# A change to a kernel

A Trainium2 kernel in Tile for eight cores. Each change is traced through the code before it is run; then its result is given, and at the end why.

## The inputs

From the reference program:

~~~python
D_MODEL = 1024
BATCH = 1
SEQ = 1024
DEPTH = 1
GRID_W = 64
CTX_LEN = 256
D_MIX = D_MODEL
D_CONV = D_MIX // 2
CONV_HEADS = 8
CONV_HEAD_DIM = D_CONV // CONV_HEADS
D_CONV_H = (CONV_HEADS // 2) * CONV_HEAD_DIM
D_SSM = D_MIX - D_CONV
SSM_GROUP = 16
SSM_GROUPS = D_SSM // SSM_GROUP
SSM_STATE = 64
D_IN = 3 * D_CONV + D_SSM
D_FF = 2816
N_MOD = 9
EPS = 1e-6
DT_MIN = 1e-3
DT_MAX = 1e-1
kernel_name = "hymba_style_conv_s5_macaron_dit_block"
_drawn_inputs = setup_float32
def setup_float32(seed: int = 0) -> dict:
    key = jax.random.key(0)
    ks = iter(jax.random.split(key, 40))
    f32 = jnp.float32
    def nrm(shape, scale):
        return scale * jax.random.normal(next(ks), shape, f32)
    def gain(shape):
        return 1.0 + nrm(shape, 0.05)
    L = DEPTH
    G, P, H = SSM_GROUPS, SSM_STATE, SSM_GROUP
    return {
        'x': nrm((BATCH, SEQ, D_MODEL), 1.0),
        'c': nrm((BATCH, D_MODEL), 1.0),
        'ctx': nrm((BATCH, CTX_LEN, D_MODEL), 1.0),
        'c_ctx': nrm((D_MODEL,), 1.0),
        'w_ada': nrm((L, D_MODEL, N_MOD * D_MODEL), 0.5 * D_MODEL ** -0.5),
        'b_ada': nrm((L, N_MOD * D_MODEL), 0.02),
        'ffn1_g_pre': gain((L, D_MODEL)),
        'ffn1_g_post': gain((L, D_MODEL)),
        'ffn1_w_gu': nrm((L, D_MODEL, 2 * D_FF), D_MODEL ** -0.5),
        'ffn1_w_down': nrm((L, D_FF, D_MODEL), D_FF ** -0.5),
        'mix_g_pre': gain((L, D_MODEL)),
        'mix_g_post': gain((L, D_MODEL)),
        'w_in': nrm((L, D_MODEL, D_IN), D_MODEL ** -0.5),
        'conv_w': nrm((L, 3, D_CONV), 3 ** -0.5),
        'ssm_lam_re': -0.5 + nrm((L, 2, G, P), 0.01),
        'ssm_lam_im': math.pi * jnp.arange(P, dtype=f32) + nrm((L, 2, G, P), 0.01),
        'ssm_log_dt': jax.random.uniform(next(ks), (L, 2, G), f32, math.log(DT_MIN), math.log(DT_MAX)),
        'ssm_b_re': nrm((L, 2, G, P, H), H ** -0.5),
        'ssm_b_im': nrm((L, 2, G, P, H), H ** -0.5),
        'ssm_c_re': nrm((L, 2, G, H, P), 0.5),
        'ssm_c_im': nrm((L, 2, G, H, P), 0.5),
        'ssm_d': nrm((L, D_SSM), 0.5),
        'w_glu': nrm((L, D_SSM, D_SSM), D_SSM ** -0.5),
        'b_glu': nrm((L, D_SSM), 0.02),
        'w_out': nrm((L, D_MIX, D_MODEL), D_MIX ** -0.5),
        'ffn2_g_pre': gain((L, D_MODEL)),
        'ffn2_g_post': gain((L, D_MODEL)),
        'ffn2_w_gu': nrm((L, D_MODEL, 2 * D_FF), D_MODEL ** -0.5),
        'ffn2_w_down': nrm((L, D_FF, D_MODEL), D_FF ** -0.5),
    }
def setup_float32(seed=0):
    import zlib
    import numpy as np
    out = dict(_drawn_inputs(seed))
    spreads = {}
    factors = {'ctx': 173.64,
     'c_ctx': 41.032,
     'ffn1_g_pre': 4.784,
     'ffn1_g_post': 6.721,
     'mix_g_post': 3.53,
     'ssm_lam_re': 200.0,
     'b_glu': 55.137,
     'ffn2_g_pre': 5.712,
     'ffn2_g_post': 7.574,
     'w_glu': 2.683,
     'ssm_lam_im': 3.648,
     'ssm_log_dt': 4.189,
     'ssm_b_re': 4.015,
     'ssm_b_im': 3.853,
     'ssm_c_re': 4.018,
     'ssm_c_im': 4.025}
    for name, (base, spread) in spreads.items():
        noise = np.random.default_rng([zlib.crc32(name.encode()), seed]).standard_normal(out[name].shape)
        drawn = base * np.exp(spread * noise) if base else spread * noise
        out[name] = jnp.asarray(drawn.astype(out[name].dtype))
    for name, factor in factors.items():
        out[name] = (out[name] * factor).astype(out[name].dtype)
    return out
def setup_inputs():
    return {k: jnp.asarray(v).astype(jnp.bfloat16) for k, v in setup_float32(0).items()}
~~~

## The kernel

This version passes the check below. Parts that the changes do not touch are left out, as marked.

~~~python
import math
import concourse.bass as bass
from concourse import mybir
from concourse.libnrt import CoreAddress, get_dma_mask_from_physical, logical_to_physical_core_id
from concourse.replica_groups import get_hbm_peer
BF = mybir.dt.bfloat16
F32 = mybir.dt.float32
I32 = mybir.dt.int32
AF = mybir.ActivationFunctionType
ALU = mybir.AluOpType
POOL = mybir.EngineType.Pool
P = 128
GROUPS = [list(range(8))]
EPS = 1e-6
MAGIC = 12582912.0
TWO_PI = 2.0 * math.pi
SIN_SCALE = TWO_PI * (1.0 - 3e-7)
NX, NC = 128, 32
NT = NX + NC
FG = [(0, 2), (2, 5), (5, 8), (8, 11)]
def input_shard_spec():
    c8 = ("core_a", "core_b", "hbm")
# ... lines 23 to 37 left out
class Kernel:
    def __init__(self, tc, ins, outs, pool, psum):
        self.tc, self.nc, self.ins, self.out = tc, tc.nc, ins, outs[0]
        self.pool, self.psum = pool, psum
        self.flip = 0
    def sb(self, shape, dtype, name, tag=None, bufs=1):
        if tag is None:
            return self.pool.tile(shape, dtype, name=name)
        return self.pool.tile(shape, dtype, name=name, tag=tag, bufs=bufs)
    def ps(self, shape, dtype, tag):
        return self.psum.tile(shape, dtype, name="ps_" + tag, tag=tag)
    def exchange(self, out, src, kind, pattern):
        with self.tc.collective(replica_groups=GROUPS, shared_outs=[out], sems=1) as cc:
            inc = cc.remote_dma_broadcast_einops(out, src, remote_sem=cc.sems[0], **{kind: pattern})
            cc.wait_inc(cc.sems[0], inc, acquire=[out])
    def to_peer(self, pairs, stream):
        tc = self.tc
        with tc.collective(replica_groups=GROUPS, shared_outs=[o for o, _ in pairs], sems=len(pairs), stream=stream) as cc:
            for arm in tc.SwitchCoreId([POOL], n=128):
                peer = get_hbm_peer(arm.pa)
                for (o, src), sem in zip(pairs, cc.sems):
                    cc.remote_dma(o, src, remote_sem=sem, pid=peer.peer_pid, routing_id=peer.peer_routing_id, dma_engine_mask=peer.peer_dma_mask)
            for (o, _), sem in zip(pairs, cc.sems):
                cc.wait_inc(sem, 16, acquire=[o])
    def rsqrt(self, v, shape, name, out=None):
        nc = self.nc
        y = self.sb(shape, F32, name + "_y")[:]
        t = self.sb(shape, F32, name + "_t")[:]
        nc.vector.tensor_scalar(out=y.bitcast(I32), in0=v.bitcast(I32), scalar1=1, scalar2=None, op0=ALU.arith_shift_right)
        nc.vector.tensor_scalar(out=y.bitcast(I32), in0=y.bitcast(I32), scalar1=-1.0, scalar2=float(0x5F3759DF), op0=ALU.mult, op1=ALU.add)
        for _ in range(2):
            nc.vector.scalar_tensor_tensor(out=t, in0=y, scalar=-0.5, in1=y, op0=ALU.mult, op1=ALU.mult)
            nc.vector.tensor_tensor(out=t, in0=t, in1=v, op=ALU.mult)
            nc.vector.scalar_tensor_tensor(out=y, in0=t, scalar=1.5, in1=y, op0=ALU.add, op1=ALU.mult)
        return y
    def evac(self, out, in_):
        self.flip ^= 1
        if self.flip:
            self.nc.scalar.copy(out=out, in_=in_)
        else:
            self.nc.vector.tensor_copy(out=out, in_=in_)
    def rms_scale(self, out, sums):
        t = self.sb(list(out.shape), F32, "rms", "rms", 2)[:]
        self.nc.scalar.activation(out=t, in_=sums, func=AF.Sqrt, scale=1.0 / 1024.0, bias=self.eps[:])
        with self.nc.allow_low_precision(reason="the scale multiplies bf16 activations"):
            self.nc.vector.reciprocal(out=out, in_=t)
    def preload(self, func, after):
        t = self.sb([1, 1], F32, "preload", "preload", 2)
        self.nc.scalar.activation(out=t[:], in_=after, func=func, scale=0.0, bias=self.eps[0:1, :])
    def hold(self, tile_elem, after, engine=None):
        if after is not None:
            (engine or self.nc.gpsimd).tensor_copy(out=tile_elem, in_=after)
    def load_gu(self, name, h, i, after=None, engine=None):
        src = self.ins[name][0].rearrange("(k p) c -> p k c", p=P)
        a, b = FG[i]
        w = self.sb([P, 8, 2, 128 * (b - a)], BF, name + str(i), "gu%d" % i)
        self.hold(w[0:1, 0, 0, 0:1], after, engine)
        for j in range(2):
            self.nc.sync.dma_start(out=w[:, :, j, :], in_=src[:, :, bass.ds(h * 1408 + (j * 2816 + a * 128), 128 * (b - a))])
        return w
    def load_down(self, name):
        return [self.load_down_part(name, i) for i in range(2)]
    def load_down_part(self, name, i, after=None):
        src = self.ins[name][0].rearrange("(f p) c -> p f c", p=P)
        a, b = ((0, 6), (6, 11))[i]
        w = self.sb([P, b - a, 1024], BF, name + str(i), "wd%d" % i)
        self.hold(w[0:1, 0, 0:1], after)
        self.nc.sync.dma_start(out=w[:], in_=src[:, a:b, :])
        return w
# ... lines 107 to 109 left out
        def mm(p, i, f, gu, k, j):
            cs = slice((f - FG[i][0]) * 128, (f - FG[i][0]) * 128 + 128)
            nc.tensor.matmul(p[:], lhsT=wgu[i][:, k, gu, cs], rhs=rhs(k, j), start=k == 0, stop=k == 7)
        def finish(pg, pu, f, cols):
            m = cols.stop - cols.start
            sg = self.sb([P, 2 * NT], BF, "ffn_sg", "ffn_sg", 2)
            nc.scalar.activation(out=sg[:, 0:m], in_=pg[:], func=AF.Silu)
            nc.vector.tensor_tensor(out=act[:, f, cols], in0=sg[:, 0:m], in1=pu[:], op=ALU.mult)
        work = [(0, None, 0)] + [(0, f, 1) for f in range(*FG[0])] + [(i, f, None) for i in (1, 2, 3) for f in range(*FG[i])]
        for step, (i, f, j) in enumerate(work):
# ... lines 120 to 139 left out
    def down_t(self, act, cols, wd, j, tag="y"):
        py = self.ps([P, 2, cols.stop - cols.start], F32, tag)
        for i in range(2):
            d = 2 * j + i
            for f in range(11):
                w = wd[0][:, f] if f < 6 else wd[1][:, f - 6]
                self.nc.tensor.matmul(py[:, i, :], lhsT=w[:, d * 128 : (d + 1) * 128], rhs=act[:, f, cols], start=f == 0, stop=f == 10)
        return py
    def down(self, act, cols, wd, half, plus=None):
        py = self.ps([P, 512], F32, "y")
        for f in range(11):
            w = wd[0][:, f] if f < 6 else wd[1][:, f - 6]
            self.nc.tensor.matmul(py[:], lhsT=act[:, f, cols], rhs=w[:, half * 512 : half * 512 + 512], start=f == 0, stop=f == 10 and not plus)
        if plus:
            self.nc.tensor.matmul(py[:], lhsT=plus[0][:], rhs=plus[1], start=False, stop=True)
        return py
    def spread(self, col, name, tag):
        bc = self.sb([P, 8, P], BF, name, tag)
        self.nc.gpsimd.tensor_copy(out=bc[:], in_=col.unsqueeze(2).to_broadcast([P, 8, P]))
        return bc
    def row_sums(self, bc, ident, tag):
        halves = []
        for half in range(2):
            ps = self.ps([P, 4, P], F32, tag)
            for k in range(4):
                self.nc.tensor.matmul(ps[:, k, :], lhsT=bc[:, 4 * half + k, :], rhs=ident, start=True, stop=True)
            halves.append(ps)
        return halves
    def row_of(self, halves, name):
        o = self.sb([P, 1024], BF, name)
        for half, ps in enumerate(halves):
            self.nc.scalar.copy(out=o[:, 512 * half : 512 * half + 512], in_=ps[:].rearrange("p k d -> p (k d)"))
        return o
    def keep_warm(self, rhs, n):
        p = self.ps([P, rhs.shape[-1]], F32, "g")
        for i in range(n):
            self.nc.tensor.matmul(p[:], lhsT=self.ones[:], rhs=rhs, start=True, stop=True)
    def build(self):
        tc, nc, ins, sb = self.tc, self.nc, self.ins, self.sb
        V = nc.vector
# ... lines 180 to 182 left out
        ident = sb([P, P], BF, "ident")
        nc.gpsimd.memset(ident[:], 0.0)
        nc.gpsimd.affine_select(out=ident[:], in_=ident[:], pattern=[[-1, P]], base=0, channel_multiplier=1, compare_op=ALU.not_equal, fill=1.0)
        self.ident = ident[:]
# ... lines 187 to 190 left out
        self.eps = sb([P, 1], F32, "eps")
# ... lines 192 to 227 left out
        def load_rest():
            wgu1.extend(self.load_gu("ffn1_w_gu", hf, i) for i in (2, 3))
            for i, r in enumerate(("re", "im")):
                for d in range(2):
                    nc.sync.dma_start(out=braw[i][64 * d : 64 * d + 64, :, :], in_=ins["ssm_b_" + r][0, d].rearrange("g p h -> p g h"))
                nc.sync.dma_start(out=craw[i][:], in_=ins["ssm_c_" + r][0].rearrange("d g h p -> (g h) d p"))
            for g in (1, 2):
                nc.sync.dma_start(out=wada[:, g], in_=wa[:, :, bass.ds(pid * 384 + g * 3072, 384)])
            return self.load_down("ffn1_w_down")
        def ada_matmuls(g):
            pa = self.ps([P, 3, 2], F32, "m")
            for i in range(3):
                for k in range(8):
                    nc.tensor.matmul(pa[:, i, :], lhsT=wada[:, g, k, i * 128 : (i + 1) * 128], rhs=cs[:, k, :], start=k == 0, stop=k == 7)
            return pa
        def ada_send(pas):
            n = 6 * len(pas)
            ma = sb([P, n], F32, "ma%d" % n)
            for i, pa in enumerate(pas):
                V.tensor_copy(out=ma[:, 6 * i : 6 * i + 6], in_=pa[:].rearrange("p i w -> p (i w)"))
            mr = sb([P, 8, n], F32, "mr%d" % n)
            self.exchange(mr[:], ma[:], "repeat", "R p f -> S p R f")
            return mr
        def finish_ada(g, mr, i=0):
            md[g] = sb([P, 24, 2], F32, "md%d" % g)
            V.tensor_tensor(out=md[g][:].rearrange("p (r i) w -> p r i w", i=3), in0=mr[:, :, 6 * i : 6 * i + 6].rearrange("p r (i w) -> p r i w", w=2), in1=vT[:, g * 24 : g * 24 + 24].rearrange("p (r i) -> p r i", i=3).unsqueeze(3).to_broadcast([P, 8, 3, 2]), op=ALU.add)
        def pre_mods(g, w):
            gs = sb([P, 8], F32, "gs%d%d" % (g, w))
            V.scalar_tensor_tensor(out=gs[:], in0=md[g][:, 8:16, w], scalar=1.0, in1=gcols[2 * g], op0=ALU.add, op1=ALU.mult)
            sh = sb([P, 8], F32, "sh%d%d" % (g, w))
            V.tensor_copy(out=sh[:], in_=md[g][:, 0:8, w])
            return gs, sh
        def post_mods(g, w, scale):
            gp = sb([P, 8], F32, "gp%d%d" % (g, w))
            V.scalar_tensor_tensor(out=gp[:], in0=md[g][:, 16:24, w], scalar=scale, in1=gcols[2 * g + 1], op0=ALU.mult, op1=ALU.mult)
            return gp
        with tc.manual_schedule(engines={mybir.EngineType.PE, mybir.EngineType.DVE, mybir.EngineType.Activation, POOL}):
# ... lines 265 to 296 left out
            XT = sb([P, 8, 2, NT], BF, "XT", "XT")
            def transpose8(src, n, sink, tags="mm", warm=0):
                for half in range(2):
                    pt = self.ps([P, 4, P], BF, tags[half])
                    for k in range(4):
                        kk = half * 4 + k
                        nc.tensor.transpose(pt[:, k, 0:n], src[0:n, kk * 128 : (kk + 1) * 128], ident[0:n, 0:n])
                    if warm:
                        self.keep_warm(self.ones[:], warm)
                    sink(slice(half * 4, half * 4 + 4), pt)
# ... lines 307 to 315 left out
                def sink(k, p):
                    copy = nc.scalar.copy if eng[k.start // 4] == "a" else V.tensor_copy
                    if i < 2:
                        copy(out=XT[:, k, i, NC:NT], in_=p[:])
                    else:
                        copy(out=XT[:, k, :, 0:NC], in_=p[:, :, 0:64].rearrange("p k (j t) -> p k j t", j=2))
# ... lines 322 to 335 left out
            def load_win(sec, slot, after=None):
                w = sb([P, 6144 if slot else 4096], BF, "win%d" % sec, "gu%d" % slot)
                self.hold(w[0:1, 0:1], after)
                win[sec] = w[:, 0:4096].rearrange("p (k c) -> p k c", k=8)
                nc.sync.dma_start(out=win[sec], in_=wi[:, :, sec * 512 : sec * 512 + 512])
                return w
            xT = sb([P, 8, NT], BF, "xT")
            gp0, late = [], []
            def small_vectors():
                pt = self.ps([P, 60], BF, "m")
                nc.tensor.transpose(pt[:], st2[0:60, :], ident[0:60, 0:60])
                V.tensor_copy(out=s2T[:], in_=pt[:])
# ... lines 348 to 352 left out
            GP = sb([P, 8, NT], BF, "GP")
# ... lines 354 to 370 left out
            def load_wins():
                load_win(3, 0)
                for sec in (1, 2):
                    load_win(sec, sec, late[0][0:1, 0, 0:1])
            then[7].append(load_wins)
            then[10].insert(0, modulations)
            act = self.gate_up(lambda k, j: XT[:, k].rearrange("p j t -> p (j t)") if j is None else XT[:, k, j], NT, wgu1, then)
            (GS, SH), shs, (gs2x, sh2x) = mv["t"], mv["shs"], mv["2"]
            selB, selT = self.selB, self.selT
            snd1 = sb([P, 8, NT], BF, "snd1", "own")
            for j in range(4):
                py = self.down_t(act, slice(NT, 2 * NT), wd1, j)
                nc.scalar.copy(out=snd1[:, 2 * j : 2 * j + 2, :], in_=py[:])
                if j == 0:
                    transpose8(xo, 128, lambda k, p: self.evac(xT[:, k, NC:NT], p[:]))
                elif j == 1:
                    transpose8(cc, 32, lambda k, p: self.evac(xT[:, k, 0:NC], p[:, :, 0:32]))
                    bcs = [self.spread(g[:], n, t) for g, n, t in zip(mv["gp"], ("gp1bc", "gp2bc"), ("row_bc", "xo"))]
                part()
            for _ in params:
                pass
            rc1 = sb([P, 8, NT], BF, "rc1", "rc")
            xg = sb([P, 8, NT], BF, "xg", "y")
            nc.gpsimd.tensor_tensor(out=xg[:], in0=xT[:], in1=GS[:], op=ALU.mult)
            self.to_peer([(rc1[:], snd1[:])], "f1")
            sqx = sb([P, 8, NT], BF, "sqx", "h")
            nc.scalar.activation(out=sqx[:], in_=xT[:], func=AF.Square)
            w = load_win(0, 3, rc1[0:1, 0, 0:1])
            wglu = w[:, 4096:6144].rearrange("p (k c) -> p k c", k=4)
            nc.sync.dma_start(out=wglu, in_=ins["w_glu"][0].rearrange("(k p) c -> p k c", p=P))
            y1, sqy, sqz, xz = (sb([P, 8, NT], BF, n, "A", 4) for n in ("y1", "sqy", "sqz", "xz"))
            z = sb([P, 8, NT], BF, "z", "r_z")
            zg = sb([P, 8, NT], BF, "zg", "n_pr")
            R = sb([P, 2, 2, 80], BF, "R")
            dg = sb([80, 2, 80], BF, "dgr", "dgr", 2)
            sm = sb([80, 2, 8], F32, "sm")
            TH = (slice(0, 80), slice(80, 160))
            stp = [self.ps([P, 4], F32, "m") for _ in TH]
            bcp = [None, None]
            twos = sb([P, 1], BF, "twos")
            V.memset(twos[:], 2.0)
            def sums(t, col, src, ks):
                for k in ks:
                    nc.tensor.matmul(stp[t][0:80, col : col + 1], lhsT=src[:, k, TH[t]], rhs=twos[:] if col == 1 else self.ones[:, 0:1], start=k == 0, stop=k == 7)
            def all_sums(t):
                for col, src in enumerate((sqy, xz, sqz)):
                    sums(t, col, src, range(8))
            def finish_y(t, j, py):
                k, c = slice(2 * j, 2 * j + 2), TH[t]
                E = V if t and j == 3 else nc.gpsimd
                V.tensor_tensor(out=y1[:, k, c], in0=rc1[:, k, c], in1=py[:], op=ALU.add)
                nc.scalar.activation(out=sqy[:, k, c], in_=y1[:, k, c], func=AF.Square)
                V.tensor_tensor(out=z[:, k, c], in0=y1[:, k, c], in1=GP[:, k, c], op=ALU.mult)
                nc.scalar.activation(out=sqz[:, k, c], in_=z[:, k, c], func=AF.Square)
                V.tensor_tensor(out=xz[:, k, c], in0=z[:, k, c], in1=xT[:, k, c], op=ALU.mult)
                E.tensor_tensor(out=zg[:, k, c], in0=z[:, k, c], in1=GS[:, k, c], op=ALU.mult)
            def inv_sqrt(t, i, src):
                q = sm[:, t, 2 + i : 3 + i]
                if i == 0:
                    V.tensor_copy(out=sm[:, t, 4:7], in_=stp[t][0:80, 1:4])
                nc.scalar.activation(out=q, in_=src, func=AF.Sqrt, scale=1.0 / 1024.0, bias=self.eps[0:80])
                V.reciprocal(out=sm[:, t, i : i + 1], in_=q)
                d = sb([80, 80], BF, "dgr", "dgr", 2)
                V.tensor_scalar(out=d[:], in0=ident[0:80, 0:80], scalar1=sm[:, t, i : i + 1], scalar2=None, op0=ALU.mult)
                return d
            def spread_scale(t, i, d):
                if i == 0:
                    bcp[t] = self.ps([P, 2, 80], F32, "g")
                nc.tensor.matmul(bcp[t][:, i, :], lhsT=self.ones[0:80, :], rhs=d[:], start=True, stop=True)
                nc.scalar.copy(out=R[:, t, i, :], in_=bcp[t][:, i, :])
            def second_sum(t):
                V.tensor_scalar(out=sm[:, t, 7:8], in0=sm[:, t, 5:6], scalar1=sm[:, t, 0:1], scalar2=sm[:, t, 4:5], op0=ALU.mult, op1=ALU.add)
                V.tensor_scalar(out=sm[:, t, 7:8], in0=sm[:, t, 7:8], scalar1=sm[:, t, 0:1], scalar2=sm[:, t, 6:7], op0=ALU.mult, op1=ALU.add)
                return sm[:, t, 7:8]
            def bc(t, i, n):
                return R[:, t, i].unsqueeze(1).to_broadcast([P, n, 80])
            def scaled_residual(t, j):
                k, c = slice(4 * j, 4 * j + 4), TH[t]
                V.tensor_tensor(out=zg[:, k, c], in0=zg[:, k, c], in1=bc(t, 0, 4), op=ALU.mult)
                V.tensor_tensor(out=zg[:, k, c], in0=zg[:, k, c], in1=xg[:, k, c], op=ALU.add)
            def down_own(t, j):
                return self.down_t(act, TH[t], wd1, j, "yu"[j % 2])
            def project_u(pu, t, js):
                for i in js:
                    for k in range(8):
                        nc.tensor.matmul(pu[:, i, :], lhsT=win[3][:, k, 128 * i : 128 * i + 128], rhs=zg[:, k, TH[t]], start=k == 0, stop=k == 7)
            sndu = sb([P, 8, NT // 2], BF, "sndu", "snd", 2)
            def split_u(t, pu):
                tmp = sb([P, 4, 80], BF, "utmp", "rot", 8)
                V.tensor_tensor(out=tmp[:], in0=pu[:], in1=bc(t, 1, 4), op=ALU.mult)
                for b in range(2):
                    for q in range(2):
                        (nc.gpsimd if b and q else V).tensor_tensor(out=sndu[64 * q : 64 * q + 64, b::2, 40 * t : 40 * t + 40], in0=tmp[64 * b : 64 * b + 64, :, q::2], in1=ush[64 * b : 64 * b + 64, :, 40 * t : 40 * t + 40], op=ALU.add)
            py = [down_own(0, j) for j in range(3)]
            pu3 = self.ps([P, 4, 2], F32, "g")
            for i in range(4):
                for k in range(8):
                    nc.tensor.matmul(pu3[:, i, :], lhsT=win[3][:, k, 128 * i : 128 * i + 128], rhs=shs[:, k, :], start=k == 0, stop=k == 7)
            ushc = sb([P, 4, 2], BF, "ushc")
            nc.scalar.copy(out=ushc[:], in_=pu3[:])
            for t in range(2):
                sums(t, 3, sqx, range(8))
            finish_y(0, 0, py[0])
            py.append(down_own(0, 3))
            for j in range(1, 4):
                finish_y(0, j, py[j])
            ush = sb([P, 4, 80], BF, "ush")
            nc.gpsimd.tensor_copy(out=ush[:, :, 0:16], in_=ushc[:, :, 0:1].to_broadcast([P, 4, 16]))
            nc.gpsimd.tensor_copy(out=ush[:, :, 16:80], in_=ushc[:, :, 1:2].to_broadcast([P, 4, 64]))
            p1 = down_own(1, 0)
            all_sums(0)
            d = inv_sqrt(0, 0, stp[0][0:80, 0:1])
            finish_y(1, 0, p1)
            p1 = down_own(1, 1)
            spread_scale(0, 0, d)
            total = second_sum(0)
            finish_y(1, 1, p1)
            d = inv_sqrt(0, 1, total)
            p1 = down_own(1, 2)
            spread_scale(0, 1, d)
            scaled_residual(0, 0)
            finish_y(1, 2, p1)
            p1 = down_own(1, 3)
            scaled_residual(0, 1)
            finish_y(1, 3, p1)
            x1 = xT
            def residual(t, c):
                nc.gpsimd.tensor_tensor(out=z[:, :, c], in0=z[:, :, c], in1=R[:, t, 0, c.start - 80 * t :].unsqueeze(1).to_broadcast([P, 8, c.stop - c.start]), op=ALU.mult)
                nc.gpsimd.tensor_tensor(out=x1[:, :, c], in0=x1[:, :, c], in1=z[:, :, c], op=ALU.add)
            pu = [self.ps([P, 4, 80], F32, "y") for _ in TH]
            all_sums(1)
            project_u(pu[0], 0, (0, 1))
            d = inv_sqrt(1, 0, stp[1][0:80, 0:1])
            spread_scale(1, 0, d)
            project_u(pu[0], 0, (2, 3))
            total = second_sum(1)
            scaled_residual(1, 0)
            d = inv_sqrt(1, 1, total)
            scaled_residual(1, 1)
            pm = self.within_chunk(0)
            spread_scale(1, 1, d)
            residual(0, slice(NC, 80))
            split_u(0, pu[0])
            project_u(pu[1], 1, range(4))
            split_u(1, pu[1])
            self.chunk_matrix(pm, 0)
            wd2 = [self.load_down_part("ffn2_w_down", 0)]
            rcvu = sb([P, 8, NT // 2], BF, "rcvu", "rcv", 1)
            self.exchange(rcvu[:], sndu[:], "rearrange", "R p S f -> S p R f")
            residual(1, slice(80, NT))
            pm = self.within_chunk(1)
            self.chunk_matrix(pm, 1)
            gp1row = self.row_of(self.row_sums(bcs[0], ident[:], "u"), "gp1row")
            h = sb([P, 8, NT], BF, "h")
            for t, c in ((0, slice(NC, 80)), (1, slice(80, NT))):
                V.tensor_tensor(out=h[:, :, c], in0=zg[:, :, c], in1=R[:, t, 1, c.start - 80 * t :].unsqueeze(1).to_broadcast([P, 8, c.stop - c.start]), op=ALU.mult)
                V.tensor_tensor(out=h[:, :, c], in0=h[:, :, c], in1=SH[:, :, c], op=ALU.add)
            def w_in_conv(sec, name, tag="y"):
                pc = self.ps([P, 4, NX], F32, tag)
                for a in range(4):
                    for k in range(8):
                        c0 = a * 128
                        nc.tensor.matmul(pc[:, a, :], lhsT=win[sec][:, k, c0 : c0 + 128], rhs=h[:, k, NC:NT], start=k == 0, stop=k == 7)
                o = sb([P, 4, NX], BF, name, "rc" if name == "vv" else name, 1)
                nc.scalar.copy(out=o[:], in_=pc[:])
                return o
            wout = sb([P, 8, 1024], BF, "wout", "wada")
# ... lines 538 to 542 left out
            for j in range(2):
# ... lines 544 to 547 left out
                pr = pu[:].rearrange("p i (r c) -> p i r c", c=20)
                g = slice(2 * j, 2 * j + 2)
                nc.scalar.copy(out=Uf[:, g, 0:32].rearrange("p i (r c) -> p i r c", c=4), in_=pr[:, :, :, 0:4])
                V.tensor_copy(out=Uf[:, g, 32:160].rearrange("p i (r c) -> p i r c", c=16), in_=pr[:, :, :, 4:20])
            vs = [self.state_inputs(Uf, j) for j in range(2)]
# ... lines 553 to 559 left out
            gs1 = [self.scan(t01, 1, 0), self.scan(t11, 1, 1)]
            st1 = self.unrotate(gs1, 1, V)
            sndc = sb([64, 8, NX], BF, "sndc", "snd", 2)
            for b in range(2):
                sl = slice(64 * b, 64 * b + 64)
                V.tensor_tensor(out=sndc[:, b::2, :], in0=cg[sl], in1=vv[sl], op=ALU.mult)
            rcvc = sb([64, 18, 64], BF, "rcvc")
            nc.gpsimd.memset(rcvc[:, 0:18:17], 0.0)
            self.exchange(rcvc[:, 1:17].rearrange("p (r a) t -> p r (a t)", r=8), sndc[:], "rearrange", "R p S f -> S p R f")
            x1t = sb([P, 1024], BF, "x1t", "own")
            for half in range(2):
                pt = self.ps([P, 4, P], BF, "m")
                for k in range(4):
                    nc.tensor.transpose(pt[:, k, :], x1[:, 4 * half + k, NC:NT], ident[:])
                nc.scalar.copy(out=x1t[:, 512 * half : 512 * half + 512], in_=pt[:].rearrange("p k d -> p (k d)"))
            bg = w_in_conv(0, "bg", "m")
            yg = sb([P, 4, 128], BF, "ge_y")
            self.readout(Uf, st0, yg, 0)
            self.readout(Uf, st1, yg, 1)
            sndy = sb([P, 8, NX // 2], BF, "sndy", "snd", 2)
            sy = sndy[:].rearrange("p s (c t) -> p t (s c)", t=4)
            for th in range(2):
                pt = self.ps([P, 2, 128], F32, "u")
                for t in range(2):
                    for g in range(4):
                        nc.tensor.matmul(pt[:, t, :], lhsT=selT[:, 2 * th + t, g].rearrange("p q c -> p (q c)"), rhs=yg[:, g, :], start=g == 0, stop=g == 3)
                (V.tensor_copy if th else nc.scalar.copy)(out=sy[:, 2 * th : 2 * th + 2, :], in_=pt[:])
            rcvy = sb([P, 8, NX // 2], BF, "rcvy", "rcv", 1)
            self.exchange(rcvy[:], sndy[:], "rearrange", "R p S f -> S p R f")
            mixr = sb([P, 8, NX], BF, "mixr", "mix", 2)
            mixv = sb([P, 8, NX], BF, "mixv", "mix", 2)
            bgl = sb([P, 4], F32, "bgl")
            V.tensor_scalar(out=bgl[:], in0=s2T[:, 16:20], scalar1=0.5, scalar2=None, op0=ALU.mult)
            sndv = sb([64, 8, NX], BF, "sndv", "snd", 2)
            dg = self.dg
            for half in range(2):
                pc = self.ps([64, 8, 64], F32, "g")
                r0 = 1 + 8 * half
                nc.tensor.matmul(pc[:], lhsT=dg[:, 0, :], rhs=rcvc[:, r0 : r0 + 8, :], start=True, stop=False)
                nc.tensor.matmul(pc[:, :, 1:64], lhsT=dg[:, 1, :], rhs=rcvc[:, r0 : r0 + 8, 0:63], start=False, stop=False)
                nc.tensor.matmul(pc[:, :, 0:63], lhsT=dg[:, 2, :], rhs=rcvc[:, r0 : r0 + 8, 1:64], start=False, stop=False)
                nc.tensor.matmul(pc[:], lhsT=dg[:, 3, :], rhs=rcvc[:, r0 - 1 : r0 + 7, :], start=False, stop=False)
                nc.tensor.matmul(pc[:], lhsT=dg[:, 4, :], rhs=rcvc[:, r0 + 1 : r0 + 9, :], start=False, stop=True)
                if half == 1:
                    for q in range(2):
                        for b in range(2):
                            (nc.scalar.copy if b else V.tensor_copy)(out=mixr[64 * b : 64 * b + 64, 4:8, 64 * q : 64 * q + 64], in_=rcvy[64 * q : 64 * q + 64, b::2])
                (V.tensor_copy if half else nc.scalar.copy)(out=sndv[:, 4 * half : 4 * half + 4, :], in_=pc[:].rearrange("p (s a) t -> p s (a t)", a=2))
            rcvv = sb([64, 8, NX], BF, "rcvv")
            self.exchange(rcvv[:], sndv[:], "rearrange", "R p S f -> S p R f")
            wgu2.append(self.load_gu("ffn2_w_gu", hf, 1, rcvv[0:1, 0, 0:1]))
            wd2.append(self.load_down_part("ffn2_w_down", 1, rcvv[0:1, 0, 0:1]))
            po = [self.ps([P, 256], F32, t) for t in "yymm"]
            sg = sb([P, 4, P], BF, "sig", "A", 4)
            for m in range(4):
                pz = self.ps([P, P], F32, ("g", "u")[m % 2])
                for k in range(4):
                    nc.tensor.matmul(pz[:], lhsT=wglu[:, k, m * 128 : (m + 1) * 128], rhs=mixr[:, 4 + k, :], start=k == 0, stop=k == 3)
                nc.scalar.activation(out=sg[:, m, :], in_=pz[:], func=AF.Tanh, bias=bgl[:, m : m + 1])
                V.scalar_tensor_tensor(out=mixv[:, 4 + m].rearrange("p (t q) -> p q t", q=2), in0=sg[:, m].rearrange("p (q t) -> p q t", q=2), scalar=1.0, in1=mixr[:, 4 + m].rearrange("p (q t) -> p q t", q=2), op0=ALU.add, op1=ALU.mult)
            for b in range(2):
                V.tensor_copy(out=mixr[64 * b : 64 * b + 64, 0:4], in_=rcvv[:, b::2])
            V.tensor_tensor(out=mixv[:, 0:4, :], in0=mixr[:, 0:4, :], in1=bg[:], op=ALU.mult)
            self.preload(AF.Sqrt, sg[0:1, 3, 0:1])
            tiny = [sb([P, 1], F32, "m2_t%d" % i)[:] for i in range(8)]
            x1sq = sb([P, 1024], BF, "x1sq", "A", 4)
# ... lines 626 to 637 left out
            def x1z(a, b):
                c = slice(256 * a, 256 * b)
                V.scalar_tensor_tensor(out=junk()[:, 0 : 256 * (b - a)], in0=z[:, c], scalar=2.0, in1=x1t[:, c], op0=ALU.mult, op1=ALU.mult, accum_out=st[:, 1, a : a + 1])
            def zz(a, b):
                nc.scalar.activation(out=junk()[:, 0 : 256 * (b - a)], in_=z[:, 256 * a : 256 * b], func=AF.Square, accum_out=st[:, 2, a : a + 1])
            def yy(i):
                nc.scalar.activation(out=junk()[:, 0:256], in_=po[i][:], func=AF.Square, accum_out=st[:, 0, i : i + 1])
            def scaled(i):
                V.tensor_tensor(out=z[:, qs[i]], in0=po[i][:], in1=gp1row[:, qs[i]], op=ALU.mult)
# ... lines 647 to 694 left out
        for half in range(2):
# ... lines 696 to 735 left out
    def ssm_decay(self, vT, pdt):
        nc, sb = self.nc, self.sb
        G = nc.gpsimd
# ... lines 739 to 751 left out
    def ssm_params(self, ident, vT, s2T, braw, craw):
        nc, sb = self.nc, self.sb
        V = nc.vector
        def tt(o, a, b, op):
            V.tensor_tensor(out=o, in0=a, in1=b, op=op)
        def ts(o, a, s1, s2, o0, o1):
            V.tensor_scalar(out=o, in0=a, scalar1=s1, scalar2=s2, op0=o0, op1=o1) if s2 is not None else V.tensor_scalar(out=o, in0=a, scalar1=s1, scalar2=None, op0=o0)
# ... lines 759 to 767 left out
        self.skip = sb([P, 4, P], BF, "skip")
        for g in range(4):
            nc.gpsimd.tensor_scalar(out=self.skip[:, g, :], in0=ident[:], scalar1=s2T[:, 24 + g : 25 + g], scalar2=None, op0=ALU.mult)
        dg = self.dg = sb([64, 5, 64], BF, "dg")
        cw = sb([64, 5], F32, "cw")
        mh = s2T[0:64, 23:24]
        V.tensor_copy(out=cw[:, 0:1], in_=s2T[0:64, 21:22])
        V.tensor_scalar(out=cw[:, 1:3], in0=s2T[0:64, 20:23:2], scalar1=mh, scalar2=None, op0=ALU.mult)
        V.tensor_tensor(out=cw[:, 3:5], in0=s2T[0:64, 20:23:2], in1=cw[:, 1:3], op=ALU.subtract)
# ... lines 777 to 781 left out
        a, b, mag = self.a, self.b, self.mag
        def frac(dst, src, add, scratch=None):
            t = scratch if scratch is not None else sb(list(dst.shape), F32, "fr%d" % self.nfr, "fr%d" % dst.shape[-1], 1)
            self.nfr += 1
            if add:
                ts(dst, src, add, None, ALU.add, None)
            elif dst is not src:
                V.tensor_copy(out=dst, in_=src)
            ts(t[:], dst, MAGIC, None, ALU.add, None)
            ts(t[:], t[:], MAGIC, None, ALU.subtract, None)
            tt(dst, dst, t[:], ALU.subtract)
# ... lines 793 to 817 left out
        self.Z = sb([P, 4, 240], BF, "Zr"), sb([P, 4, 240], BF, "Zi")
        W = self.W = [sb([P, 4, 17, 16], BF, "W%d" % i) for i in range(2)]
# ... lines 820 to 822 left out
        V.tensor_copy(out=p8[:], in_=fs[:, :, 10])
# ... lines 824 to 838 left out
        V.scalar_tensor_tensor(out=t0[:], in0=mag[:, :, 9], scalar=1.0, in1=tanh_a[:], op0=ALU.add, op1=ALU.mult)
        tt(t0[:], t0[:], cs[:, :, 9], ALU.mult)
        V.scalar_tensor_tensor(out=t1[:], in0=sh2[:], scalar=-2.0, in1=sh2[:], op0=ALU.mult, op1=ALU.mult)
        tt(re1[:], t0[:], t1[:], ALU.add)
        V.tensor_copy(out=im1[:], in_=Li[:, :, 9])
# ... lines 844 to 847 left out
        V.reciprocal(out=den[:], in_=den[:])
# ... lines 849 to 867 left out
        C = []
# ... lines 869 to 874 left out
        def products(lre, lim, x, y, nm):
            bl = lambda t: t.unsqueeze(3).to_broadcast([P, 4, 9, 16])
            bx = lambda t: t[:].unsqueeze(2).to_broadcast([P, 4, 9, 16])
            q = [sb([P, 4, 9, 16], F32, "cm_%s%d" % (nm, i), "A", 4) for i in range(4)]
            for i, (l, v) in enumerate(((lre, x), (lim, y), (lim, x), (lre, y))):
                if i == 2 and nm == "c":
                    yield
                V.tensor_tensor(out=q[i][:], in0=bl(l), in1=bx(v), op=ALU.mult)
            return q
        yield
        F, B = slice(0, 64), slice(64, 128)
# ... lines 886 to 888 left out
        for i in range(2):
            bl = sb([P, 4, 9, 16], BF, "BQ%d" % i, ("rcv", "cg")[i])
            V.tensor_tensor(out=bl[:], in0=q[2 * i][:], in1=q[2 * i + 1][:], op=ALU.add if i else ALU.subtract)
            bls.append(bl)
        for z, src in zip(self.Z, (Br, Bi)):
            nc.gpsimd.tensor_copy(out=z[:, :, 112:128], in_=src[:])
        yield
        yield
        self.BL = []
        for i, bl in enumerate(bls):
            pt = self.ps([P, 2, 4, P], BF, "m")
            o = sb([P, 4, P], BF, "BLT%d" % i)
            for d in range(2):
                for g in range(4):
                    nc.tensor.transpose(pt[:, d, g, :], bl[:, g, 1 - d : 9 - d].rearrange("p s h -> p (s h)"), ident[:])
            for d in range(2):
                nc.scalar.copy(out=o[:, :, 64 * d : 64 * d + 64], in_=pt[:, d, :, 64 * d : 64 * d + 64])
            self.BL.append(o)
            yield
        q = yield from products(Lr[:, :, 0:9], Li[:, :, 0:9], C[0], C[1], "c")
        yield
        fl = lambda t: t.rearrange("p g n h -> p g (n h)")
        for r, o in ((F, 8), (B, 0)):
            V.tensor_tensor(out=W[0][r, :, o : o + 9], in0=q[0][r], in1=q[1][r], op=ALU.subtract)
            V.scalar_tensor_tensor(out=fl(W[1][r, :, o : o + 9]), in0=fl(q[2][r]), scalar=-1.0, in1=fl(q[3][r]), op0=ALU.mult, op1=ALU.subtract)
        self.W = W
        yield
    def within_chunk(self, half):
        Zr, Zi = self.Z
        pm = self.ps([P, 2, P], F32, "g")
        for gg in range(2):
            g = 2 * half + gg
            for s in range(8):
                for i, (z, w) in enumerate(((Zr, self.W[0]), (Zi, self.W[1]))):
                    self.nc.tensor.matmul(pm[:, gg, :], lhsT=z[:, g, 112 - 16 * s : 240 - 16 * s], rhs=w[:, g, 8 - s : 16 - s, :].rearrange("p t h -> p (t h)"), start=s == 0 and i == 0, stop=False)
            self.nc.tensor.matmul(pm[:, gg, :], lhsT=self.ident, rhs=self.skip[:, g, :], start=False, stop=True)
        return pm
    def chunk_matrix(self, pm, half):
        if half == 0:
            self.M = self.sb([P, 4, P], BF, "Mx")
        self.nc.scalar.copy(out=self.M[:, 2 * half : 2 * half + 2, :], in_=pm[:])
    def state_inputs(self, Uf, j):
        nc, sb = self.nc, self.sb
        v = []
        for i, tag in enumerate(("g", "u")):
            p = self.ps([P, 2, 160], F32, tag)
            for gg in range(2):
                g = 2 * j + gg
                nc.tensor.matmul(p[0:64, gg, :], lhsT=self.BL[i][:, g, 0:64], rhs=Uf[:, g, :], start=True, stop=True)
                for c in (slice(0, 32), slice(32, 160)):
                    nc.tensor.matmul(p[64:128, gg, c], lhsT=self.BL[i][:, g, 64:128], rhs=Uf[:, g, c][:, ::-1], start=True, stop=True)
            o = sb([P, 2, 160], BF, "v%d%d" % (i, j))
            nc.scalar.copy(out=o[:], in_=p[:])
            v.append(o)
        return v
    def rotate(self, v, j, i, E):
        gs = slice(2 * j, 2 * j + 2)
        ta, tb = (self.sb([P, 2, 160], BF, "rot%d%d%s" % (i, j, n), "rot", 8) for n in "ab")
        E.tensor_tensor(out=ta[:], in0=v[i][:], in1=self.cosT[:, gs], op=ALU.mult)
        E.tensor_tensor(out=tb[:], in0=v[1 - i][:], in1=(self.nsinT if i else self.sinT)[:, gs], op=ALU.mult)
        E.tensor_tensor(out=ta[:], in0=ta[:], in1=tb[:], op=ALU.add)
        return ta
    def scan(self, t, j, i):
        g = self.sb([P, 2, 160], BF, "gs%d%d" % (i, j))
        fl = lambda x: x.rearrange("p g n -> p (g n)")
        self.nc.vector.tensor_tensor_scan(out=fl(g[:]), data0=fl(self.rho[:, 2 * j : 2 * j + 2]), data1=fl(t[:]), initial=0.0, op0=ALU.mult, op1=ALU.add)
        return g
    def unrotate(self, gs, j, E):
        p = self.sb([P, 4, 2, 128], BF, "prd%d" % j, ("n_pr", "r_z")[j])
        gr, gi = (g[:, :, 31:159] for g in gs)
        co, si, ns = (t[:, 2 * j : 2 * j + 2, 31:159] for t in (self.cosT, self.sinT, self.nsinT))
        for i, (a, b) in enumerate(((gr, co), (gi, ns), (gr, si), (gi, co))):
            E.tensor_tensor(out=p[:, i], in0=a, in1=b, op=ALU.mult)
        return p
    def readout(self, Uf, st, yg, j):
        nc = self.nc
        py = self.ps([P, 2, 128], F32, "y")
        for gg in range(2):
            g = 2 * j + gg
            nc.tensor.matmul(py[:, gg, :], lhsT=self.M[:, g, :], rhs=Uf[:, g, 32:160], start=True, stop=False)
            for i in range(4):
                w = self.W[i // 2]
                nc.tensor.matmul(py[:, gg, :], lhsT=w[:, g, 9:17].rearrange("p t h -> p (t h)"), rhs=st[:, i, gg, :], start=False, stop=False)
                nc.tensor.matmul(py[:, gg, :], lhsT=w[:, g, 0:8].rearrange("p t h -> p (t h)"), rhs=st[:, i, gg, ::-1], start=False, stop=i == 3)
        nc.scalar.activation(out=yg[:, 2 * j : 2 * j + 2, :], in_=py[:], func=AF.Gelu_apprx_tanh)
def kernel(tc, ins, outs):
    with tc.tile_pool(name="sb", bufs=1) as pool, tc.tile_pool(name="ps", bufs=2, space=bass.MemoryType.PSUM) as psum:
        with tc.manual_schedule(engines={mybir.EngineType.SP}):
            Kernel(tc, ins, outs, pool, psum).build()
~~~

## The check

Each version is built for the chip and then run in the instruction-level simulator with its race detector on. The run must end, and the outputs must be finite and agree with the reference within bounds. A version can fail by a data race, a semaphore race, a deadlock, NaN or inf, wrong values, a read of memory that it has not written, or a refusal by the build. The simulator fills memory that was never written with NaN and refuses most reads of bytes that still belong to an earlier tile. Tile gives a tile its slot at its first write; tiles of one tag take their slots in the order in which the code first writes them, while other ready work may be reordered; a deadlock over slots is found when the kernel is built.

## Change 1, to the kernel above

~~~diff
--- before.py
+++ after.py
@@ -402,7 +402,6 @@
             z = sb([P, 8, NT], BF, "z", "r_z")
             zg = sb([P, 8, NT], BF, "zg", "n_pr")
             R = sb([P, 2, 2, 80], BF, "R")
-            dg = sb([80, 2, 80], BF, "dgr", "dgr", 2)
             sm = sb([80, 2, 8], F32, "sm")
             TH = (slice(0, 80), slice(80, 160))
             stp = [self.ps([P, 4], F32, "m") for _ in TH]
@@ -424,12 +423,14 @@
                 nc.scalar.activation(out=sqz[:, k, c], in_=z[:, k, c], func=AF.Square)
                 V.tensor_tensor(out=xz[:, k, c], in0=z[:, k, c], in1=xT[:, k, c], op=ALU.mult)
                 E.tensor_tensor(out=zg[:, k, c], in0=z[:, k, c], in1=GS[:, k, c], op=ALU.mult)
-            def inv_sqrt(t, i, src):
-                q = sm[:, t, 2 + i : 3 + i]
-                if i == 0:
-                    V.tensor_copy(out=sm[:, t, 4:7], in_=stp[t][0:80, 1:4])
-                nc.scalar.activation(out=q, in_=src, func=AF.Sqrt, scale=1.0 / 1024.0, bias=self.eps[0:80])
-                V.reciprocal(out=sm[:, t, i : i + 1], in_=q)
+            def inv_sqrt(t, i, src, step):
+                if step == 0:
+                    q = sm[:, t, 2 + i : 3 + i]
+                    nc.scalar.activation(out=q, in_=src, func=AF.Sqrt, scale=1.0 / 1024.0, bias=self.eps[0:80])
+                    if i == 0:
+                        V.tensor_copy(out=sm[:, t, 4:7], in_=stp[t][0:80, 1:4])
+                    return q
+                V.reciprocal(out=sm[:, t, i : i + 1], in_=src)
                 d = sb([80, 80], BF, "dgr", "dgr", 2)
                 V.tensor_scalar(out=d[:], in0=ident[0:80, 0:80], scalar1=sm[:, t, i : i + 1], scalar2=None, op0=ALU.mult)
                 return d
@@ -461,55 +462,60 @@
                 for b in range(2):
                     for q in range(2):
                         (nc.gpsimd if b and q else V).tensor_tensor(out=sndu[64 * q : 64 * q + 64, b::2, 40 * t : 40 * t + 40], in0=tmp[64 * b : 64 * b + 64, :, q::2], in1=ush[64 * b : 64 * b + 64, :, 40 * t : 40 * t + 40], op=ALU.add)
-            py = [down_own(0, j) for j in range(3)]
+            py = [down_own(0, j) for j in range(4)]
+            for j in range(4):
+                finish_y(0, j, py[j])
+            p1 = down_own(1, 0)
             pu3 = self.ps([P, 4, 2], F32, "g")
             for i in range(4):
                 for k in range(8):
                     nc.tensor.matmul(pu3[:, i, :], lhsT=win[3][:, k, 128 * i : 128 * i + 128], rhs=shs[:, k, :], start=k == 0, stop=k == 7)
             ushc = sb([P, 4, 2], BF, "ushc")
             nc.scalar.copy(out=ushc[:], in_=pu3[:])
-            for t in range(2):
-                sums(t, 3, sqx, range(8))
-            finish_y(0, 0, py[0])
-            py.append(down_own(0, 3))
-            for j in range(1, 4):
-                finish_y(0, j, py[j])
             ush = sb([P, 4, 80], BF, "ush")
             nc.gpsimd.tensor_copy(out=ush[:, :, 0:16], in_=ushc[:, :, 0:1].to_broadcast([P, 4, 16]))
             nc.gpsimd.tensor_copy(out=ush[:, :, 16:80], in_=ushc[:, :, 1:2].to_broadcast([P, 4, 64]))
-            p1 = down_own(1, 0)
-            all_sums(0)
-            d = inv_sqrt(0, 0, stp[0][0:80, 0:1])
+            sums(0, 3, sqx, range(8))
             finish_y(1, 0, p1)
             p1 = down_own(1, 1)
+            all_sums(0)
+            d = inv_sqrt(0, 0, stp[0][0:80, 0:1], 0)
+            finish_y(1, 1, p1)
+            p1 = down_own(1, 2)
+            sums(1, 3, sqx, range(8))
+            d = inv_sqrt(0, 0, d, 1)
+            finish_y(1, 2, p1)
+            p1 = down_own(1, 3)
             spread_scale(0, 0, d)
             total = second_sum(0)
-            finish_y(1, 1, p1)
-            d = inv_sqrt(0, 1, total)
-            p1 = down_own(1, 2)
-            spread_scale(0, 1, d)
-            scaled_residual(0, 0)
-            finish_y(1, 2, p1)
-            p1 = down_own(1, 3)
-            scaled_residual(0, 1)
             finish_y(1, 3, p1)
             x1 = xT
             def residual(t, c):
                 nc.gpsimd.tensor_tensor(out=z[:, :, c], in0=z[:, :, c], in1=R[:, t, 0, c.start - 80 * t :].unsqueeze(1).to_broadcast([P, 8, c.stop - c.start]), op=ALU.mult)
                 nc.gpsimd.tensor_tensor(out=x1[:, :, c], in0=x1[:, :, c], in1=z[:, :, c], op=ALU.add)
             pu = [self.ps([P, 4, 80], F32, "y") for _ in TH]
+            pm = self.ps([P, 2, P], F32, "u")
+            self.within_chunk(pm, 0)
+            d0 = inv_sqrt(0, 1, total, 0)
             all_sums(1)
+            scaled_residual(0, 0)
+            d1 = inv_sqrt(1, 0, stp[1][0:80, 0:1], 0)
+            scaled_residual(0, 1)
+            d1 = inv_sqrt(1, 0, d1, 1)
+            total = second_sum(1)
+            d0 = inv_sqrt(0, 1, d0, 1)
+            residual(0, slice(NC, 80))
             project_u(pu[0], 0, (0, 1))
-            d = inv_sqrt(1, 0, stp[1][0:80, 0:1])
-            spread_scale(1, 0, d)
+            spread_scale(1, 0, d1)
+            spread_scale(0, 1, d0)
             project_u(pu[0], 0, (2, 3))
-            total = second_sum(1)
+            self.within_chunk(pm, 1)
+            d1 = inv_sqrt(1, 1, total, 0)
             scaled_residual(1, 0)
-            d = inv_sqrt(1, 1, total)
+            d1 = inv_sqrt(1, 1, d1, 1)
             scaled_residual(1, 1)
-            pm = self.within_chunk(0)
-            spread_scale(1, 1, d)
-            residual(0, slice(NC, 80))
+            spread_scale(1, 1, d1)
+            residual(1, slice(80, NT))
             split_u(0, pu[0])
             project_u(pu[1], 1, range(4))
             split_u(1, pu[1])
@@ -517,8 +523,9 @@
             wd2 = [self.load_down_part("ffn2_w_down", 0)]
             rcvu = sb([P, 8, NT // 2], BF, "rcvu", "rcv", 1)
             self.exchange(rcvu[:], sndu[:], "rearrange", "R p S f -> S p R f")
-            residual(1, slice(80, NT))
-            pm = self.within_chunk(1)
+            pm = self.ps([P, 2, P], F32, "u")
+            for g in (2, 3):
+                self.within_chunk(pm, g)
             self.chunk_matrix(pm, 1)
             gp1row = self.row_of(self.row_sums(bcs[0], ident[:], "u"), "gp1row")
             h = sb([P, 8, NT], BF, "h")
@@ -566,12 +573,6 @@
             rcvc = sb([64, 18, 64], BF, "rcvc")
             nc.gpsimd.memset(rcvc[:, 0:18:17], 0.0)
             self.exchange(rcvc[:, 1:17].rearrange("p (r a) t -> p r (a t)", r=8), sndc[:], "rearrange", "R p S f -> S p R f")
-            x1t = sb([P, 1024], BF, "x1t", "own")
-            for half in range(2):
-                pt = self.ps([P, 4, P], BF, "m")
-                for k in range(4):
-                    nc.tensor.transpose(pt[:, k, :], x1[:, 4 * half + k, NC:NT], ident[:])
-                nc.scalar.copy(out=x1t[:, 512 * half : 512 * half + 512], in_=pt[:].rearrange("p k d -> p (k d)"))
             bg = w_in_conv(0, "bg", "m")
             yg = sb([P, 4, 128], BF, "ge_y")
             self.readout(Uf, st0, yg, 0)
@@ -586,6 +587,12 @@
                 (V.tensor_copy if th else nc.scalar.copy)(out=sy[:, 2 * th : 2 * th + 2, :], in_=pt[:])
             rcvy = sb([P, 8, NX // 2], BF, "rcvy", "rcv", 1)
             self.exchange(rcvy[:], sndy[:], "rearrange", "R p S f -> S p R f")
+            x1t = sb([P, 1024], BF, "x1t", "own")
+            for half in range(2):
+                pt = self.ps([P, 4, P], BF, "m")
+                for k in range(4):
+                    nc.tensor.transpose(pt[:, k, :], x1[:, 4 * half + k, NC:NT], ident[:])
+                nc.scalar.copy(out=x1t[:, 512 * half : 512 * half + 512], in_=pt[:].rearrange("p k d -> p (k d)"))
             mixr = sb([P, 8, NX], BF, "mixr", "mix", 2)
             mixv = sb([P, 8, NX], BF, "mixv", "mix", 2)
             bgl = sb([P, 4], F32, "bgl")
@@ -913,16 +920,12 @@
             V.scalar_tensor_tensor(out=fl(W[1][r, :, o : o + 9]), in0=fl(q[2][r]), scalar=-1.0, in1=fl(q[3][r]), op0=ALU.mult, op1=ALU.subtract)
         self.W = W
         yield
-    def within_chunk(self, half):
-        Zr, Zi = self.Z
-        pm = self.ps([P, 2, P], F32, "g")
-        for gg in range(2):
-            g = 2 * half + gg
-            for s in range(8):
-                for i, (z, w) in enumerate(((Zr, self.W[0]), (Zi, self.W[1]))):
-                    self.nc.tensor.matmul(pm[:, gg, :], lhsT=z[:, g, 112 - 16 * s : 240 - 16 * s], rhs=w[:, g, 8 - s : 16 - s, :].rearrange("p t h -> p (t h)"), start=s == 0 and i == 0, stop=False)
-            self.nc.tensor.matmul(pm[:, gg, :], lhsT=self.ident, rhs=self.skip[:, g, :], start=False, stop=True)
-        return pm
+    def within_chunk(self, pm, g):
+        o = pm[:, g % 2, :]
+        for s in range(8):
+            for z, w in zip(self.Z, self.W):
+                self.nc.tensor.matmul(o, lhsT=z[:, g, 112 - 16 * s : 240 - 16 * s], rhs=w[:, g, 8 - s : 16 - s, :].rearrange("p t h -> p (t h)"), start=s == 0 and w is self.W[0], stop=False)
+        self.nc.tensor.matmul(o, lhsT=self.ident, rhs=self.skip[:, g, :], start=False, stop=True)
     def chunk_matrix(self, pm, half):
         if half == 0:
             self.M = self.sb([P, 4, P], BF, "Mx")
~~~

### Trace

**Step 1. The hunks in order.**
- H1 removes a `dg` tile of tag "dgr" from `build`.
- H2 splits `inv_sqrt` into step 0 (Sqrt into `sm`, copy from `stp`) and step 1 (reciprocal, diagonal `d`).
- H3 reorders the mixing front: `down_own` (PSUM "y","u"), `pu3` ("g"), `sums` (`stp`, "m"), `spread_scale` (`bcp`, "g"), `within_chunk` (PSUM tag "g" becomes "u"), and both `residual` calls.
- H4 replaces the second `pm` by a "u" tile filled for g = 2, 3.
- H5 and H6 move the `x1t` block (SBUF "own", PSUM "m") behind the `rcvy` exchange.
- H7 rewrites `within_chunk(pm, g)` for one group.

**Step 2. H1.** Does anything read the removed `dg`? No printed line writes or reads it before `dg = self.dg`, which is a different tile ([64, 5, 64]). The remaining "dgr" tiles are [80, 80], so the tag's slot shrinks from 320 to 160 bytes per partition. Nothing printed depends on it.

**Step 3. H2, values.** Step 0 with i = 0 writes `sm` column 2, then copies `stp[t][0:80, 1:4]` to columns 4:7 and returns the column 2 AP. Step 1 takes it as `src`, writes column 0 and builds `d`. With i = 1, column 3 goes to column 1, and the `if i == 0` copy is skipped. `second_sum(t)` reads columns 0, 4, 5, 6 and writes 7.
Does each caller pass the right thing? For t = 0: `d = inv_sqrt(0, 0, stp..., 0)`, then `inv_sqrt(0, 0, d, 1)`, then `total = second_sum(0)`, then `d0 = inv_sqrt(0, 1, total, 0)`. That last line is before `total = second_sum(1)`, so the rebinding is harmless. For t = 1: steps (1,0,·,0), (1,0,·,1), `second_sum(1)`, (1,1,total,0), (1,1,d1,1). Every step 1 receives a q, and every `spread_scale` receives a diagonal.
ACT and DVE both read `stp[t]`'s bank in step 0, now in the other order. Tile serializes two engines on one bank within a tensor, so no collision arises.

**Step 4. "dgr" slots, two.** First writes run d(0,0), d(1,0), d(0,1), d(1,1). The third needs d(0,0) freed; its only reader is the matmul of `spread_scale(0, 0, d)`, written before `all_sums(1)`. The fourth needs d(1,0) freed, by `spread_scale(1, 0, d1)`, which is written before `d1 = inv_sqrt(1, 1, d1, 1)`. On PE that matmul waits for d(1,0) only, which DVE built earlier. No cycle.

**Step 5. PSUM "y" and "u" at the front.** Four `down_own(0, j)` take y, u, y, u, and now all precede `finish_y`. Could that exhaust slots? Two slots per tag hold exactly these four, and earlier "y" tiles are read by the `snd1` copies above. Formerly py[3] was also written before py[1]'s reader `finish_y(0, 1)`, so both "u" slots were already in use there.
Then `down_own(1, 0)` needs py[0] freed: `finish_y(0, 0)` is above it, and its DVE add needs only `rc1` and py[0]. (1,1) needs py[1], (1,2) py[2], (1,3) py[3]; all four readers are above.
DVE order is finish_y(0,0..3), finish_y(1,0), the `stp[0]` copy, finish_y(1,1), reciprocal and `d`, finish_y(1,2), `second_sum(0)`, finish_y(1,3). PE order is down(1,0), pu3, sums(0,3), down(1,1), all_sums(0), down(1,2), sums(1,3), down(1,3), spread(0,0). Does any PE entry wait on a DVE entry that waits on a later PE entry? The copy needs all_sums(0); down(1,2) needs only finish_y(0,2). It closes.

**Step 6. The remaining tiles in "u", "y", "g", "m".**
- "u": p1(1,1), p1(1,3), first pm, second pm, two `row_sums` halves. The first pm needs finish_y(1,1), the second finish_y(1,3), the first half `chunk_matrix(pm, 0)`, the second half `chunk_matrix(pm, 1)`; each is written earlier.
- "y": pu[0] and pu[1] follow p1(1,0) and p1(1,2), whose readers are above.
- "g": pu3, bcp[0], bcp[1]. The last needs the `ushc` copy, which is above. Moving pm out of "g" only eases this tag.
- "m": stp[0] then stp[1]; stp[1]'s first write is now `sums(1, 3, ...)`. No other printed "m" tile falls between.

**Step 7. Accumulation groups.** The Trainium skill says in its PSUM page that a `first_mm` matmul clears written bits of the whole bank, not data, and so hurts only a group still open there. In `stp[t]` each column runs k = 0..7 to its end before the next starts: 3, then 0, 1, 2. In the first pm, `within_chunk(pm, 0)` ends with `stop=True` long before `within_chunk(pm, 1)` starts; groups between them go to `stp`, `pu`, `bcp`, other banks. Likewise bcp[0] half 0 is complete and copied before half 1. `project_u(pu[0], 0, (0, 1))` finishes both its groups before the interruption.

**Step 8. H7's start flag and indices.** `zip(self.Z, self.W)` gives (Zr, W[0]), (Zi, W[1]); `w is self.W[0]` is true only for the first, because `self.W` is a list of stored tiles. With s = 0 the first matmul starts; s = 0 second, s = 3 both and s = 7 both accumulate; the skip matmul stops. Slices at s = 7 are 0:128 and 1:9, and at s = 0 they are 112:240 and 8:16, unchanged. Column g % 2 is 0, 1 for g = 0, 1 and again for 2, 3. `chunk_matrix(pm, 0)` reads after both groups, as does `chunk_matrix(pm, 1)`. Z, W and skip are done by `for _ in params: pass`.

**Step 9. Data order in the tail of H3.** Is R written before each reader? R(0,0) comes from spread_scale(0,0), before `scaled_residual(0, ·)` and residual(0). R(1,0) comes before `scaled_residual(1, ·)` and residual(1). R(0,1) comes before split_u(0), and R(1,1) before split_u(1). Both halves of `scaled_residual(t, ·)` precede project_u for that t, and no `zg` column is scaled twice. `all_sums(1)` follows finish_y(1,3).
`residual(0, slice(32, 80))` overwrites `z` and `xT` columns 32:80; finish_y(0,·) and the sqx and xg readers are earlier in code, so Tile orders them. residual(1) covers 80:160 after all finish_y(1,·). `ush` is written before split_u, and `residual` is defined before its first call.

**Step 10. H5 and H6.** Who reads `x1t` between the old and new place? The bg conv, `readout`, selT matmuls and the exchange do not. Its first printed reader, `x1z`, is later. No printed line in between writes `x1` or takes the "own" tag. "m" order becomes bg, pt, pt, then two po tiles; each predecessor has an ACT copy above. The exchange needs `sndy` and the peers and nothing from the moved block, so ACT and PE entries moved past it add no cross-core cycle.

**Step 11. Weighing.** No fault was found. The riskiest change is the in-order PE/DVE interleaving over two-slot PSUM tags, closed by `finish_y(0, j, py[j])` standing above every `down_own(1, j)`. The next is the split pm group, closed by `stop=True` on the skip matmul before the second group opens. Left-out lines 538–547 are unseen, and nothing printed there conflicts. The forecast is that the version passes.

Verdict before the run: it passes the check (chance of passing: 88 in 100).

### Result

The version passed the check.

## Why change 1 passed

A near version deadlocked:

~~~text
concourse.bass_interp.DeadlockException: Deadlock detected!
Tile ps_g_1665 (needed by I-1666, InstMatmult from kernel.py::440) is waiting for a slot of tag 'g' of pool 'ps' (bufs=2); all of that tag's slots are held by ps_g_1577, ps_g_1590.
If the tiles on a line above must be live at the same time, raise bufs= for their tag or give some of them another tag.
Core 0, ins I-1667, InstTensorCopy from kernel.py::441 deadlocked waiting for instruction I-1666, InstMatmult from kernel.py::440 to complete in instruction I-1667
Core 0, ins I-1668, InstMatmult from kernel.py::440 deadlocked waiting for instruction I-1666, InstMatmult from kernel.py::440 to start in instruction I-1668
[cut]
~~~

From that version to this one:

~~~diff
--- before.py
+++ after.py
@@ -495,5 +495,5 @@
                 nc.gpsimd.tensor_tensor(out=x1[:, :, c], in0=x1[:, :, c], in1=z[:, :, c], op=ALU.add)
             pu = [self.ps([P, 4, 80], F32, "y") for _ in TH]
-            pm = self.ps([P, 2, P], F32, "g")
+            pm = self.ps([P, 2, P], F32, "u")
             self.within_chunk(pm, 0)
             d0 = inv_sqrt(0, 1, total, 0)
@@ -524,5 +524,5 @@
             rcvu = sb([P, 8, NT // 2], BF, "rcvu", "rcv", 1)
             self.exchange(rcvu[:], sndu[:], "rearrange", "R p S f -> S p R f")
-            pm = self.ps([P, 2, P], F32, "g")
+            pm = self.ps([P, 2, P], F32, "u")
             for g in (2, 3):
                 self.within_chunk(pm, g)
~~~

The place that could most easily have broken is the pair of slots behind PSUM tag "g" (`bufs=2`). The change puts `spread_scale(1, 0, d1)` ahead of `spread_scale(0, 1, d0)`, so `bcp[0]` is still to be written and copied when `bcp[1]` gets its first write. It also splits the chunk matrix: `pm` is written by `within_chunk(pm, 0)` and stays live until `within_chunk(pm, 1)` and `chunk_matrix(pm, 0)`.

With `pm` in "g", that is three live tiles. The near version's message says so: `ps_g_1665`, needed by I-1666, waits while `ps_g_1577` and `ps_g_1590` hold both slots. The numbers, one for each tile and each instruction in code order, fit `bcp[0]` (1577), `pm` (1590) and `bcp[1]` (1665). I-1666 and I-1667 are the matmul and copy of `spread_scale(1, 0, d1)`, and I-1668, stuck behind them, is the matmul of `spread_scale(0, 1, d0)`. PE runs in code order under `tc.manual_schedule`, so the releasing matmuls stand behind the blocked one.

`pm = self.ps([P, 2, P], F32, "u")` prevents this: "g" then holds only `bcp[0]` and `bcp[1]`, whose slot from `pu3` is freed by `nc.scalar.copy(out=ushc[:], in_=pu3[:])`. In "u", `pm` takes the slot of the `p1` of `down_own(1, 1)`, read by `finish_y(1, 1, p1)` above. Before the change, both `spread_scale(0, ...)` calls came before `bcp[1]`. The slot rule comes from the check's text and the message.

On a chip. No chip run of this version is shown, and a pass in the simulator leaves that open.

The trace in hindsight. Step 6 decided it: its "g" list of `pu3`, `bcp[0]`, `bcp[1]`, with the `ushc` copy above the last, is the real closing. It understated the retagging with "only eases this tag"; the near run shows that with `pm` in "g" the build deadlocks.

Step 4 is false in "waits for d(1,0) only": that matmul is also the first write of `bcp[1]` and needs a "g" slot, the very wait that failed nearby. Step 3 is incomplete in "reads columns 0, 4, 5, 6": the second line of `second_sum` also reads column 7, which its first line wrote. Step 5 is false in "needs only `rc1` and py[0]": that add is the first write of `y1` and also needs a slot of tag "A", which the `q` tiles of `products` used before; their readers stand above, so nothing failed there. Step 11 ranked the "y" and "u" interleaving as riskiest, but the near failure was in "g". The pass settles the doubt about lines 538–547 for the simulator.

To carry over. When in-order matmuls are interleaved anew or a PSUM tile is filled in two parts, count for each tag the tiles live at every first write, against `bufs`, and check that the reader or last writer that frees a slot neither stands behind that first write on the in-order queue nor waits for work that does.
